# A change to a kernel

A Trainium2 kernel in Tile. Each change is traced through the code before it is run; then its result is given, and at the end why.

## The inputs

From the reference program:

~~~python
D_MODEL = 2048
BATCH = 1
SEQ = 256
DEPTH = 1
MIX_WIDTH = D_MODEL
DIFF_WIDTH = MIX_WIDTH // 2
MLA_WIDTH = MIX_WIDTH - DIFF_WIDTH
DIFF_HEAD_DIM = 64
DIFF_V_DIM = 2 * DIFF_HEAD_DIM
DIFF_HEADS = DIFF_WIDTH // DIFF_V_DIM
DIFF_ROT_DIM = DIFF_HEAD_DIM // 4
ROPE_THETA = 500000.0
LAMBDA_INIT_STD = 0.1
MLA_V_DIM = 128
MLA_HEADS = MLA_WIDTH // MLA_V_DIM
MLA_NOPE_DIM = 128
MLA_ROPE_DIM = 64
MLA_ROPE_THETA = 10000.0
Q_LORA_RANK = D_MODEL // 4
KV_LORA_RANK = D_MODEL // 8
D_FF = 4 * D_MODEL
Q_BLOCK = 128
NORM_EPS = 1e-6
N_MOD = 6
DIFF_Q_COLS = DIFF_HEADS * 2 * DIFF_HEAD_DIM
DIFF_K_COLS = DIFF_HEADS * 2 * DIFF_HEAD_DIM
DIFF_V_COLS = DIFF_HEADS * DIFF_V_DIM
IN_COLS = DIFF_Q_COLS + DIFF_K_COLS + DIFF_V_COLS + Q_LORA_RANK + KV_LORA_RANK + MLA_ROPE_DIM
HEAD_DIM = 64
A_Q_HEADS = 12
A_KV_HEADS = 4
A_GROUP = A_Q_HEADS // A_KV_HEADS
WINDOW = 128
BLOCK = 128
B_HEADS = 12
C_HEADS = 4
C_HEAD_DIM = 128
MEM_TOKENS = 256
N_BRANCHES = 3
EPS = 1e-6
def setup_inputs(seed=0):
    out = dict(first_inputs(seed))
    for name, value in second_inputs(seed + 1).items():
        if name != "x":
            out[name + "_2"] = value
    return out
def setup_inputs(seed=0):
    import zlib
    import numpy as np
    out = dict(_drawn_inputs(seed))
    spreads = {}
    factors = {'g_norm_mix': 8.0,
     'lambda_q1': 46.634,
     'lambda_k1': 64.0,
     'lambda_q2': 8.0,
     'lambda_k2': 8.0,
     'g_diff_sub': 7.286,
     'g_q_a': 8.0,
     'g_kv_a': 8.0,
     'g_norm_ffn': 3.498,
     'g_final': 2.795,
     'norm_gain_2': 7.348,
     'mem_norm_gain_2': 8.0,
     'q_gain_a_2': 8.0,
     'k_gain_a_2': 8.0,
     'sinks_a_2': 64.0,
     'q_gain_b_2': 8.0,
     'k_gain_b_2': 8.0,
     'q_gain_c_2': 8.0,
     'k_gain_c_2': 8.0}
    for name, (base, spread) in spreads.items():
        noise = np.random.default_rng([zlib.crc32(name.encode()), seed]).standard_normal(out[name].shape)
        drawn = base * np.exp(spread * noise) if base else spread * noise
        out[name] = __import__('jax').numpy.asarray(drawn.astype(out[name].dtype))
    for name, factor in factors.items():
        out[name] = (out[name] * factor).astype(out[name].dtype)
    return out
~~~

## The kernel

This version passes the check below. Parts that the changes do not touch are left out, as marked.

~~~python
import math
from contextlib import ExitStack
import numpy as np
import concourse.bass as bass
import concourse.tile as tile
from concourse import mybir
from concourse._compat import with_exitstack
F32 = mybir.dt.float32
F32R = mybir.dt.float32r
I32 = mybir.dt.int32
AF = mybir.ActivationFunctionType
ALU = mybir.AluOpType
AX = mybir.AxisListType
P = 128
T = 256
D = 2048
KT = D // P
EPS = 1e-6
BIG = 1e30
LAMBDA_INIT = 0.8 - 0.6 * float(np.exp(-0.3 * 0))
MLA_H, DIFF_H = 8, 8
A_ORDER = [0, 3, 1, 4, 2, 5, 6, 9, 7, 10, 8, 11]
NG = 4
GK = KT // NG
W_IN_STRIPS = [(512, 2), (320, 2)] + [(512, 2)] * 6
W2_STRIPS = [(512, 2), (512, 2), (268, 2), (512, 2), (512, 2), (512, 2), (384, 2), (384, 2), (512, 2)]
SMALL = {}
_off = 0
for _n, _w in [
    ("c", 16), ("g_mix", 16), ("g_ffn", 16), ("g_final", 16), ("g_norm2", 16), ("g_mem", 16),
    ("b_ada", 96), ("g_q_a", 4), ("g_kv_a", 2), ("g_diff", 1), ("qga", 1), ("kga", 1), ("qgb", 1),
    ("kgb", 1), ("qgc", 1), ("kgc", 1), ("sinks", 12), ("b_forget", 12), ("lam", 256),
]:
    SMALL[_n] = (_off, _w)
    _off += _w
NSMALL = _off
CONST = {}
_off = 0
for _n, _w in [("ident", 128), ("inv", 40), ("tri", 128), ("rel", 384), ("mask", 384)]:
    CONST[_n] = (_off, _w)
    _off += _w
NCONST = _off
def slopes():
    return [float(np.float32(2.0) ** np.float32(-8.0 * h / 12.0)) for h in range(1, 13)]
@with_exitstack
def block_kernel(ctx: ExitStack, tc: tile.TileContext, I: dict, out: bass.AP):
    nc = tc.nc
    PSUM = bass.MemoryType.PSUM
    R = dict(inn=1.2, inn3=0.0, lat=0.8, att=1.3, out=1.1, out2=1.1, mk=1.0, ff1=0.5, ff2=0.5)
    B = dict(raw=5, mraw=4, hi=4, lo=4, u=47, tmp=5, mm=3, sc=2, tp=2, o=1)
    A = dict(memp=1, outp=3, mla=1.0, diff=0.8, a=0.7, b=0.6, fly=8, pl=(0, 2, 3, 5, 6), n1=64, gr=(4, 4, 4, 4), pn=8, pl2=1, ahead=0, mp=8, fm=4, y1=2, y2=1, ml=2, m1=1, wl=6, ya=1, yb=1, yf=1)
    cp = ctx.enter_context(tc.tile_pool(name="cp", bufs=1))
    ring = ctx.enter_context(tc.tile_pool(name="ring", bufs=1))
    up = ctx.enter_context(tc.tile_pool(name="up", bufs=1))
    tp = ctx.enter_context(tc.tile_pool(name="tp", bufs=1))
    pp = ctx.enter_context(tc.tile_pool(name="pp", bufs=1, space=PSUM))
    ctx.enter_context(tc.manual_schedule())
    uid = [0]
    def nm(s):
        uid[0] += 1
        return f"{s}_{uid[0]}"
    def U(shape=(P, 512), dt=F32, s="u"):
        return up.tile(list(shape), dt, tag="u", bufs=B["u"], name=nm(s))
    def small(w, s="s"):
        return tp.tile([P, w], F32, tag="small", bufs=11, name=nm(s), padded_shape=[P, 40])
    def tmp(shape=(P, 256), s="t"):
        return tp.tile(list(shape), F32, tag="tmp", bufs=B["tmp"], name=nm(s))
    def bank(tag):
        return pp.tile([P, 512], F32, tag=tag, bufs=B[tag], name=nm(tag))
    consts = cp.tile([P, CONST["tri"][0]], F32, name="consts")
    late = []
    smalls = cp.tile([P, NSMALL], F32, name="smalls")
    posi = cp.tile([P, 2], I32, name="posi")
    nc.sync.dma_start(smalls, I["smalls"])
    nc.sync.dma_start(posi, I["pos"])
    nc.sync.dma_start(consts, I["consts"][:, 0:CONST["tri"][0]])
    xT = cp.tile([P, KT, T], F32, name="xT")
    for q in range(4):
        nc.sync.dma_start(xT[:, 4 * q:4 * q + 4, :], I["xT"][q].rearrange("p (k t) -> p k t", t=T))
    def C(n):
        o, w = CONST[n]
        if o < CONST["tri"][0]:
            return consts[:, o:o + w]
        o -= CONST["tri"][0]
        return late[0][:, o:o + w]
    def S(n, i=None):
        o, w = SMALL[n]
        return smalls[:, o:o + w] if i is None else smalls[:, o + i:o + i + 1]
    ident = C("ident")
    ones = cp.tile([P, P], F32, name="ones")
    nc.gpsimd.memset(ones, 1.0)
    neghalf = cp.tile([P, 32], F32, name="neghalf")
    nc.gpsimd.memset(neghalf, -0.5)
    def act(out_, in_, func=AF.Copy, **kw):
        return nc.scalar.activation(out_, in_, func, **kw)
    def ts(out_, in_, s1, op0, s2=None, op1=None, eng=None, **kw):
        eng = eng or nc.vector
        if op1 is None:
            return eng.tensor_scalar(out_, in_, s1, None, op0, **kw)
        return eng.tensor_scalar(out_, in_, s1, s2, op0, op1, **kw)
    def tt(out_, a, b, op, eng=None):
        return (eng or nc.vector).tensor_tensor(out_, a, b, op)
    def stt(out_, a, s, b, op0, op1, eng=None):
        return (eng or nc.vector).scalar_tensor_tensor(out_, a, s, b, op0, op1)
    def f(ap):
        return ap.bitcast(F32)
    def split(act_t, v):
        act(act_t[:, 0:T], v)
        tt(act_t[:, T:2 * T], v, f(act_t[:, 0:T]), ALU.subtract)
    def mm(o, a, b, start, stop, **kw):
        return nc.tensor.matmul(o, a, b, start=start, stop=stop, **kw)
    def tr(o, i):
        return nc.tensor.transpose(o, i, ident)
    main = []
    plan = []
    at = dict(dma=0, rdy=0, take=0)
    raws, ready = {}, {}
    slot = [0]
    waiting = []
    heads, flying = [], []
    pace = dict(mod=1.0, head=0.0, until=10**6)
    credit = dict(mod=0.0, head=0.0)
    def prefetch():
        while at["rdy"] < min(len(plan), at["take"] + B["hi"]):
            load()
            src, w, plain = plan[at["rdy"]]
            raw = raws[at["rdy"]]
            if plain:
                ready[at["rdy"]] = raw, None
            else:
                hi = ring.tile([P, 1024], F32R, tag="hi", bufs=B["hi"], name=nm("hi"))
                act(hi[:, :w], raw[:, :w])
                lo = ring.tile([P, 1024], F32R, tag="lo", bufs=B["lo"], name=nm("lo"))
                tt(lo[:, :w], raw[:, :w], f(hi[:, :w]), ALU.subtract)
                ready[at["rdy"]] = hi, lo
                raws.pop(at["rdy"])
            at["rdy"] += 1
        load()
    def load():
        while at["dma"] < len(plan) and len(raws) < B["raw"]:
            src, w, _ = plan[at["dma"]]
            raw = ring.tile([P, 1024], F32, tag="raw", bufs=B["raw"], name=nm("raw"))
            nc.sync.dma_start(raw[:, :w], src)
            raws[at["dma"]] = raw
            at["dma"] += 1
    def take():
        r = ready.pop(at["take"])
        raws.pop(at["take"], None)
        at["take"] += 1
        return r
    def later(n, fn):
        waiting.append((slot[0] + n, fn))
    def end_slot():
        slot[0] += 1
        due = [w for w in waiting if w[0] <= slot[0]]
        for w in due:
            waiting.remove(w)
            w[1]()
        for g in list(flying):
            if next(g, None) is None:
                flying.remove(g)
        if heads and len(flying) < A["fly"]:
            credit["head"] = min(credit["head"] + pace["head"], 2.0)
            while heads and credit["head"] >= 1.0:
                credit["head"] -= 1.0
                g = heads.pop(0)
                if next(g, None) is not None:
                    flying.append(g)
        credit["mod"] += pace["mod"]
        while credit["mod"] >= 1.0:
            credit["mod"] -= 1.0
            if gat["step"] < pace["until"]:
                mod_step()
    def idle(n):
        for _ in range(n):
            end_slot()
    def drain():
        while waiting or heads or flying:
            end_slot()
    def land():
        while heads or flying:
            end_slot()
    def do(fn, *a):
        main.append((None, lambda: fn(*a)))
    def run():
        for chunks, g in main:
            if chunks:
                plan.extend(chunks)
        for chunks, g in main:
            if not chunks:
                g()
                continue
            it = g()
            for _ in chunks:
                prefetch()
                next(it)
                end_slot()
    def at_pace(**kw):
        do(lambda: pace.update(kw))
    def ws(srcs, acts, evac, comb=False, plain=()):
        w = 1024
        def body():
            ps = bank("mm")
            n = len(srcs) * (w // P)
            k = 0
            for c in range(len(srcs)):
                hi, lo = take()
                for j in range(w // P):
                    if c in plain:
                        mm(ps[:, 0:T], hi[:, j * P:(j + 1) * P], acts.plain(k), k == 0, k == n - 1)
                        k += 1
                        continue
                    ws_mm(ps, hi[:, j * P:(j + 1) * P], lo[:, j * P:(j + 1) * P], acts[k], k == 0, k == n - 1, comb)
                    k += 1
                if c == len(srcs) - 1:
                    evac(ps)
                yield 1
        main.append(([(s, w, c in plain) for c, s in enumerate(srcs)], body))
    def ws_mm(ps, wh, wl, a, start, stop, comb):
        if comb:
            mm(ps[:, 0:T], wh, a[:, 0:T], start, False)
            mm(ps[:, 0:T], wh, a[:, T:2 * T], False, False)
            mm(ps[:, 0:T], wl, a[:, 0:T], False, stop)
        else:
            mm(ps[:, 0:2 * T], wh, a, start, stop)
            mm(ps[:, 0:T], wl, a[:, 0:T], False, stop, skip_group_check=True)
    def xs(srcs, kpc, n, acts, evac, plain=()):
        def body():
# ... lines 229 to 231 left out
            for c in range(len(srcs)):
# ... lines 233 to 237 left out
                for j in range(0 if c in plain else kpc):
                    wh, wl = hi[:, j * n:(j + 1) * n], lo[:, j * n:(j + 1) * n]
                    a = acts[k]
                    for t in range(2):
                        ah, al = a[:, t * P:(t + 1) * P], a[:, T + t * P:T + (t + 1) * P]
                        mm(ps[t][:, :n], ah, wh, k == 0, False)
                        mm(ps[t][:, :n], ah, wl, False, False)
                        mm(ps[t][:, :n], al, wh, False, k == last)
                    k += 1
# ... lines 247 to 250 left out
    def halves(ps, out_):
        t = tmp(s="hv")
        act(t, ps[:, T:2 * T])
        tt(out_, ps[:, 0:T], t, ALU.add)
    def rsqrt(out_, ssq, n, w):
        ts(out_, ssq, 1.0 / n, ALU.mult, EPS, ALU.add, eng=nc.gpsimd)
        tt(out_, out_, neghalf[:, :w], ALU.pow, eng=nc.gpsimd)
    def sums(accs):
        ps = bank("tp")
        for t in range(2):
            for i, a in enumerate(accs):
                mm(ps[:, t:t + 1], a[:, t * P:(t + 1) * P], ones[:, 0:1], i == 0, i == len(accs) - 1)
        o = cp.tile([P, 2], F32, name=nm("cols"))
        nc.vector.tensor_copy(o, ps[:, 0:2])
        return o
    def rstd_cols(accs, n=D):
        o = sums(accs)
        rsqrt(o, o, n, 2)
        return o
    def bcast(cols):
        ps = bank("tp")
        for t in range(2):
            mm(ps[:, t * P:(t + 1) * P], cols[:, t:t + 1].to_broadcast([P, P]), ident, True, True)
        o = tp.tile([P, T], F32, tag="rstdb", bufs=2, name=nm("rstdb"))
        act(o, ps[:, :T])
        return o
    silu = cp.tile([P, 16], F32, name="silu")
# ... lines 278 to 281 left out
    silu_row = cp.tile([P, D], F32, tag="late", bufs=1, name="silu_row")
# ... lines 283 to 287 left out
    mod = cp.tile([P, 96], F32, name="mod")
    amod = cp.tile([P, 32], F32, name="amod")
    gsteps = []
    gat = dict(dma=0, step=0)
    graw = {}
    mods, gates = {}, {}
    B0 = SMALL["b_ada"][0]
    GROUPS = [[(sum(sizes[:i]), n) for i, n in enumerate(sizes)] for sizes in (A["gr"], (4, 4, 4, 4))]
    NG = len(GROUPS[0])
    def mod_pair(which, g, gain):
        k0, n = GROUPS[which][g]
        b = 48 * which + k0
        def fin():
            o1 = SMALL[gain][0] + k0
            a = amod[:, 16 * which + k0:16 * which + k0 + n]
            stt(a, mod[:, b + 16:b + 16 + n], 1.0, smalls[:, o1:o1 + n], ALU.add, ALU.mult)
            mods[which, g] = mod[:, b:b + n], a
            if which == 0:
                hacts[g] = mod_acts(0, g, (n - 2, n - 1))
        cols = [b + i for i in range(n)] + [b + 16 + i for i in range(n)]
        gsteps.extend((c, h, fin if (c, h) == (cols[-1], 1) else None) for c in cols for h in range(2))
    def mod_gate(which):
        b = 48 * which + 32
        def fin():
            gates[which] = mod[:, b:b + 16]
        gsteps.extend((b + i, h, fin if (i, h) == (15, 1) else None) for i in range(16) for h in range(2))
    def mod_load():
        while gat["dma"] < min(gat["limit"], gat["step"] + B["mraw"]):
            raw = ring.tile([P, 1024], F32, tag="mraw", bufs=B["mraw"], name=nm("mraw"))
            c, h, _ = gsteps[gat["dma"]]
            nc.sync.dma_start(raw, I["wada"][c, h])
            graw[gat["dma"]] = raw
            gat["dma"] += 1
# ... lines 321 to 325 left out
        raw = graw.pop(i)
# ... lines 327 to 334 left out
    def need(d, key):
        while key not in d:
            mod_step()
        return d[key]
# ... lines 339 to 344 left out
    def qk_norm(o, w, d):
        nh = w // d
        sq = U(s="sq")
        act(sq[:, :w], o[:, :w], AF.Square)
        ss = small(nh)
        o3 = o[:, :w].rearrange("p (h d) -> p h d", d=d)
        def norm():
            nc.vector.tensor_reduce(ss, sq[:, :w].rearrange("p (h d) -> p h d", d=d), AX.X, ALU.add)
            rsqrt(ss, ss, d, nh)
        later(2, norm)
        later(3, lambda: tt(o3, o3, ss.unsqueeze(2).to_broadcast([P, nh, d]), ALU.mult))
    def to_fm(srcs, c0, gain):
        ps = bank("tp")
        for b in range(2):
            for t in range(2):
                tr(ps[:, b * T + t * P:b * T + (t + 1) * P], srcs[t][:, c0 + b * P:c0 + (b + 1) * P])
        o = U(s="fm")
        if gain is None:
            act(o, ps)
        else:
            act(o, ps, AF.Copy, scale=gain)
        return o
    def sq_acc(acc, src, first):
        sq = U(s="sq2")
        act(sq, src, AF.Square)
        if first:
            tt(acc, sq[:, 0:T], sq[:, T:2 * T], ALU.add, eng=nc.gpsimd)
        else:
            tt(acc, acc, sq[:, 0:T], ALU.add, eng=nc.gpsimd)
            tt(acc, acc, sq[:, T:2 * T], ALU.add, eng=nc.gpsimd)
    plains = {}
    def mod_acts(which, g, keep=()):
# ... lines 377 to 382 left out
        for j in range(n):
            o.append(U(dt=F32R, s="hact"))
            act(o[j][:, 0:T], t[j], AF.Identity, bias=sh[:, j:j + 1])
            if j in keep:
                if j == keep[0]:
                    pl = U(s="plain")
                plains[g, j] = pl[:, (j % 2) * T:(j % 2) * T + T]
                act(plains[g, j], t[j], AF.Identity, bias=sh[:, j:j + 1])
        for j in range(n):
            stt(o[j][:, T:], t[j], sh[:, j:j + 1], f(o[j][:, 0:T]), ALU.add, ALU.subtract)
        return o
    posf = cp.tile([P, 2], F32, name="posf")
    cosT = cp.tile([P, 2, 40], F32, name="cosT")
    sinT = cp.tile([P, 2, 40], F32, name="sinT")
    lam = cp.tile([P, 1], F32, name="lam")
    gdiff = cp.tile([P, 1], F32, name="gdiff")
    def tables():
        gp = nc.gpsimd
        gp.tensor_copy(posf, posi)
        TWO_PI = 2.0 * math.pi
# ... lines 403 to 405 left out
        MAGIC = 1.5 * 2**23
        PIF = 3.1415925
# ... lines 408 to 422 left out
    def sines():
        for tab in (sinT, cosT):
            act(tab, tab, AF.Sin)
    def lambdas():
        le = small(2)
        o0, _ = SMALL["lam"]
        for i in range(2):
            lp = tmp((P, 64))
            tt(lp, smalls[:, o0 + 128 * i:o0 + 128 * i + 64], smalls[:, o0 + 128 * i + 64:o0 + 128 * i + 128], ALU.mult)
            nc.vector.tensor_reduce(le[:, i:i + 1], lp, AX.X, ALU.add)
        act(le, le, AF.Exp)
        tt(lam, le[:, 1:2], le[:, 0:1], ALU.subtract)
        ts(lam, lam, -LAMBDA_INIT, ALU.add)
        ts(gdiff, S("g_diff"), 1.0 - LAMBDA_INIT, ALU.mult)
# ... lines 437 to 452 left out
    PLAIN = [(g, s) for g in range(NG) for s in A["pl"] if g < NG - 1 or s < 2]
    class Late:
        def __init__(self, fn, plain=None):
            self.fn = fn
            self.fp = plain
        def __getitem__(self, i):
            return self.fn()[i]
        def plain(self, i):
            return self.fp(i)
    def in_strip(g, s):
# ... lines 463 to 465 left out
        def evac(ps):
            for t in range(2):
                if g == 0:
                    proj[s, t] = U(s="proj")
                    act(proj[s, t][:, :n], ps[t][:, :n])
                elif (2 * s + t) * A["pn"] % 16 < A["pn"]:
                    p = U(s="part")
                    act(p[:, :n], ps[t][:, :n])
                    later(A["pl2"], lambda p=p, t=t: tt(proj[s, t][:, :n], p[:, :n], proj[s, t][:, :n], ALU.add, eng=nc.gpsimd))
                else:
                    tt(proj[s, t][:, :n], ps[t][:, :n], proj[s, t][:, :n], ALU.add)
# ... lines 477 to 481 left out
    def x_norm():
# ... lines 483 to 494 left out
        rx = cp.tile([P, 2], F32, name="rx")
# ... lines 496 to 512 left out
    for g in range(NG):
        do(lambda g=g: need(hacts, g))
        if g == NG - 1:
            at_pace(mod=R["inn3"], until=10**6)
        else:
            k0, n = GROUPS[0][g + 1]
            at_pace(mod=R["inn"] * n / GROUPS[0][g][1], until=4 * (k0 + n) + A["ahead"])
        for s in range(8 if g < NG - 1 else 2):
            in_strip(g, s)
    cqs = cp.tile([P, 4], F32, name="cqs")
# ... lines 523 to 540 left out
    def lat_act(s, k, gcol):
        ps = bank("tp")
        for t in range(2):
            tr(ps[:, t * P:(t + 1) * P], proj[s, t][:, k * P:(k + 1) * P])
        a = U(dt=F32R, s="lact")
        act(a[:, 0:T], ps[:, :T], AF.Copy, scale=gcol)
        stt(a[:, T:], ps[:, :T], gcol, f(a[:, 0:T]), ALU.mult, ALU.subtract)
        return a
    ckv, cq = [], []
    def lat_acts():
        later(4, lambda: cq.extend(lat_act(0, k, S("g_q_a", k)) for k in range(2)))
        later(5, lambda: cq.extend(lat_act(0, k, S("g_q_a", k)) for k in range(2, 4)))
        later(6, lambda: ckv.extend(lat_act(1, k, S("g_kv_a", k)) for k in range(2)))
        later(7, rope_keys)
    def rope_keys():
        ps = bank("tp")
        for t in range(2):
            tr(ps[:, t * P:(t + 1) * P], krd[t])
        krT[0] = U((P, T), s="krT")
        act(krT[0], ps[:, :T])
    qr, qrT, vm = [], [], []
    qnT, knT = {}, {}
    def qr_evac(ps):
        for t in range(2):
            o = U(s="qr")
            act(o, ps[t])
            rope(o.rearrange("p (h d) -> p h d", d=64), 8, 32, t, 0, nc.vector)
            qr.append(o)
# ... lines 569 to 583 left out
    def kn_chunk(h2):
        lat_chunk(I["wkvb_k"][h2], knT, ckv, 4 * h2, 2)
    def qn_chunk(h2):
        lat_chunk(I["wqb_n"][h2], qnT, cq, 2 * h2, 4)
    def v_chunk(s):
        def evac(ps):
            vs = []
            for t in range(2):
                o = U(s="vm")
                act(o, ps[t])
                vs.append(o)
            vm.append(vs)
        xs([I["wkvb_v"][s]], 2, 512, ckv, evac)
    def maxes(sc, scale):
        m = small(2)
        nc.vector.tensor_reduce(m, sc.rearrange("p (q k) -> p q k", k=T), AX.X, ALU.max, negate=True)
        ts(m, m, scale, ALU.mult)
        return m
    def exps(sc, scale, m):
        e = U(s="e")
        sm = small(2)
        for q in range(2):
            act(e[:, q * T:(q + 1) * T], sc[:, q * T:(q + 1) * T], AF.Exp, scale=scale, bias=m[:, q:q + 1],
                accum_out=sm[:, q:q + 1])
        return e, sm
    def pT(e):
        ps = bank("tp")
        for k in range(2):
            for q in range(2):
                tr(ps[:, k * T + q * P:k * T + (q + 1) * P], e[:, q * T + k * P:q * T + (k + 1) * P])
        o = U(s="pT")
        act(o, ps)
        return o
    def full_att(parts, scale, v, vc, done):
# ... lines 618 to 626 left out
        for q in range(2):
            ts(e[:, q * T:(q + 1) * T], e[:, q * T:(q + 1) * T], r[:, q:q + 1], ALU.mult)
        for _ in range(A["yf"]):
            yield 1
        pt = pT(e)
# ... lines 632 to 641 left out
        def done(o):
            a = U(dt=F32R, s="mix")
            t = tmp(s="om")
            act(t, o[:, :T])
            act(a[:, 0:T], t)
            def low():
                tt(a[:, T:], t, f(a[:, 0:T]), ALU.subtract)
                mix[8 + h] = a
            later(1, low)
        yield from full_att([(qnT[h], knT[h]), (qr_, krT[0][r0:r0 + 64, :])], 192 ** -0.5, vm[h // 4], (h % 4) * P, done)
    dqT, dkT = {}, {}
    def diff_rope(s):
        for t in range(2):
            rope(proj[s, t].rearrange("p (h d) -> p h d", d=64), 8, 8, t, 32, nc.gpsimd)
    def diff_fm(s):
        dst, h0 = (dqT, 4 * (s - 2)) if s < 4 else (dkT, 4 * (s - 4))
        for b in range(2):
            o = to_fm([proj[s, 0], proj[s, 1]], 256 * b, None)
            for i in range(2):
                dst[h0 + 2 * b + i] = o[:, i * T:(i + 1) * T]
    def diff_head(h):
# ... lines 663 to 675 left out
        for q in range(2):
            sl = slice(q * T, (q + 1) * T)
            ts(e0[:, sl], e0[:, sl], r0[:, q:q + 1], ALU.mult)
            stt(e0[:, sl], e1[:, sl], r1[:, q:q + 1], e0[:, sl], ALU.mult, ALU.add)
        for _ in range(A["y1"]):
            yield 1
        pt = pT(e0)
# ... lines 683 to 698 left out
        for q in range(2):
            ts(o[:, q * P:(q + 1) * P], o[:, q * P:(q + 1) * P], ss[:, q:q + 1], ALU.mult)
        for _ in range(A["y2"]):
            yield 1
        ps = bank("tp")
# ... lines 704 to 709 left out
        p = mixp[h // 2][:, (h % 2) * T:(h % 2) * T + T]
        act(p, ps[:, :T], AF.Copy, scale=gdiff)
        def low():
            tt(a[:, T:], p, f(a[:, 0:T]), ALU.subtract)
            mix[h] = a
        later(1, low)
    def resid(ps, gate, k):
        stt(xT[:, k, :], ps[:, 0:T], gate[:, k:k + 1], xT[:, k, :], ALU.mult, ALU.add)
        stt(xT[:, k, :], ps[:, T:2 * T], gate[:, k:k + 1], xT[:, k, :], ALU.mult, ALU.add)
    def sumsq(accs, src, k, scale=None):
        kw = {} if scale is None else {"scale": scale}
        if k in (0, KT - 1):
            accs.append(tp.tile([P, T], F32, tag="accs", bufs=3, name=nm("acc")))
            act(accs[-1], src, AF.Square, **kw)
        else:
            t = tmp(s="sqs")
            act(t, src, AF.Square, **kw)
            tt(accs[0], accs[0], t, ALU.add, eng=nc.gpsimd)
    macts, memr = [], []
    memacc = cp.tile([P, T], F32, name="memacc")
    def mem_prep():
        raws_ = {}
        first = not memr
        macts.clear()
        if first and A["memp"]:
            for q in range(9):
                if q < 8:
                    raws_[q] = U(s="mem")
                    nc.sync.dma_start(raws_[q], I["memT"][q])
                if q:
                    raw = raws_[q - 1]
                    sq_acc(memacc, raw, q == 1)
                    for j in range(2):
                        act(raw[:, j * T:(j + 1) * T], raw[:, j * T:(j + 1) * T], AF.Copy,
                            scale=S("g_mem", 2 * q - 2 + j))
                        macts.append(raw[:, j * T:(j + 1) * T])
                yield 1
            return
        n = A["ml"]
        for q in range(9 + n):
            if q < 8:
                raws_[q] = U(s="mem")
                nc.sync.dma_start(raws_[q], I["memT"][q])
            if n <= q < 8 + n:
                for j in range(2):
                    a = U(dt=F32R, s="mact")
                    act(a[:, 0:T], raws_[q - n][:, j * T:(j + 1) * T], AF.Copy, scale=S("g_mem", 2 * (q - n) + j))
                    macts.append(a)
                if first:
                    sq_acc(memacc, raws_[q - n], q == n)
            if q > n:
                raw = raws_.pop(q - n - 1)
                for j in range(2):
                    k = 2 * (q - n - 1) + j
                    stt(macts[k][:, T:], raw[:, j * T:(j + 1) * T], S("g_mem", k), f(macts[k][:, 0:T]), ALU.mult,
                        ALU.subtract)
            yield 1
    mkT, mv = [], []
    def mem_strip(s):
        def evac(ps):
            kn = []
            for t in range(2):
                o = U(s="mkv")
                act(o, ps[t], AF.Copy, scale=memr[0][:, t:t + 1])
                if s == 0:
                    kn.append(o)
                    qk_norm(o, 512, P)
                else:
                    mv.append(o)
            if s == 0:
                later(7, lambda: mkT.extend([to_fm(kn, 0, S("kgc")), to_fm(kn, 256, S("kgc"))]))
        xs([I["wmem"][s, i] for i in range(8)], 2, 512, Late(lambda: macts, lambda k: macts[k]), evac,
           range(8) if s == 0 and A["memp"] else ())
    do(lat_norm)
    at_pace(mod=R["lat"])
    do(lat_acts)
    for s in (2, 4, 6):
        in_strip(NG - 1, s)
    do(lambda: [diff_rope(s) for s in (2, 4)])
    xs([I["wqb_r"][i] for i in range(2)], 2, 512, cq, qr_evac)
    kn_chunk(0)
    qn_chunk(0)
    v_chunk(0)
    do(lambda: qrT.extend([to_fm(qr, 0, None), to_fm(qr, 256, None)]))
    do(lambda: heads.extend([mla_head(h) for h in range(8)]))
    at_pace(head=A["mla"], mod=R["att"])
    qn_chunk(1)
    kn_chunk(1)
    do(diff_fm, 2)
    qn_chunk(2)
    v_chunk(1)
    do(diff_fm, 4)
    qn_chunk(3)
    do(lambda: heads.extend([diff_head(h) for h in range(4)]))
    in_strip(NG - 1, 3)
    do(lambda: later(2, lambda: diff_rope(3)))
    in_strip(NG - 1, 5)
    do(lambda: later(2, lambda: diff_rope(5)))
    do(lambda: later(A["fm"], lambda: diff_fm(3)))
    do(lambda: later(A["fm"] + 1, lambda: diff_fm(5)))
    in_strip(NG - 1, 7)
    do(lambda: later(A["fm"] + 1, lambda: heads.extend([diff_head(h) for h in range(4, 8)])))
    at_pace(head=A["diff"], mod=R["out"])
    half = {}
    def wait_heads(n):
        while sum(m is None for m in mix[8:]) > 0:
            end_slot()
    do(wait_heads, 0)
    def store_half(nb):
        def evac(ps):
            if nb % 2 == 0:
                half[nb // 2] = U(s="half")
            act(half[nb // 2][:, (nb % 2) * T:(nb % 2) * T + T], ps[:, :T])
        return evac
    for nb in range(16):
        if nb == A["mp"]:
            do(lambda: heads.append(mem_prep()))
        ws([I["wout"][nb, 1]], Late(lambda: mix[8:]), store_half(nb), True)
    do(drain)
    do(need, gates, 0)
    at_pace(mod=R["out2"])
    if A["mp"] > 15:
        do(lambda: heads.append(mem_prep()))
    at_pace(head=1.0)
    acc1 = []
    def add_half(nb):
        def evac(ps):
            h = half[nb // 2][:, (nb % 2) * T:(nb % 2) * T + T]
            tt(h, ps[:, :T], h, ALU.add)
            stt(xT[:, nb, :], h, gates[0][:, nb:nb + 1], xT[:, nb, :], ALU.mult, ALU.add)
            later(1 if nb == KT - 1 else 2, lambda: sumsq(acc1, xT[:, nb, :], nb))
        return evac
    for nb in range(16):
        ws([I["wout"][nb, 0]], Late(lambda: mix, lambda k: mixp[k // 2][:, (k % 2) * T:(k % 2) * T + T]), add_half(nb), True,
           (0,) if A["outp"] and nb % A["outp"] == A["outp"] - 1 else ())
    facts = []
    def f_acts(gs):
        for g in gs:
            need(mods, (1, g))
            facts.extend(mod_acts(1, g))
    def ff_norm():
        r = rstd_cols(acc1)
        def fin():
            rb[0] = bcast(r)
            later(1, lambda: f_acts([0, 1]))
        later(1, fin)
    do(lambda: later(2, ff_norm))
    do(lambda: later(4, lambda: memr.append(rstd_cols([memacc]))))
    at_pace(mod=R["mk"])
    mem_strip(0)
    def wait_facts(n):
        while len(facts) < n:
            end_slot()
    do(wait_facts, 8)
    at_pace(mod=R["ff1"])
    hid = {}
    def hid_at(i):
        return hid[i // 2][:, (i % 2) * T:(i % 2) * T + T]
    def ff1_half(i):
        def evac(ps):
            if i % 2 == 0:
                hid[i // 2] = U(s="hid")
            act(hid_at(i), ps[:, 0:T])
        ws([I["wff1"][i, 0]], facts, evac, True)
    def ff1_rest(i, full):
        def evac(ps):
            if full and i % 2 == 0:
                hid[i // 2] = U(s="hid")
            h = hid_at(i)
            if full:
                act(h, ps[:, 0:T], AF.Relu)
                act(h, h, AF.Square)
                return
            tt(h, ps[:, 0:T], h, ALU.add)
            def relu2():
                act(h, h, AF.Relu)
                act(h, h, AF.Square)
            later(2, relu2)
        if full:
            ws([I["wff1"][i, 0], I["wff1"][i, 1]], facts, evac, True)
        else:
            ws([I["wff1"][i, 1]], Late(lambda: facts[8:]), evac, True)
    N1 = A["n1"]
    for i in range(N1):
        if i == N1 - 1:
            do(f_acts, [2, 3])
        ff1_half(i)
    for i in range(64):
        ff1_rest(i, i >= N1)
    do(need, gates, 1)
    def late_consts():
        late.append(cp.tile([P, NCONST - CONST["tri"][0]], F32, tag="late", bufs=1, name="late", padded_shape=[P, D]))
        nc.sync.dma_start(late[0], I["consts"][:, CONST["tri"][0]:])
    do(late_consts)
    aa = {}
    def ff_acts(q, ks):
        for k in ks:
            a = U(dt=F32R, s="ffa")
            split(a, hid_at(16 * q + k))
            aa[q, k] = a
    gg = cp.tile([P, 16], F32, name="gg")
    acc1b, acc2 = [], []
    do(lambda: tt(gg, S("g_final"), S("g_norm2"), ALU.mult))
    at_pace(head=0.5)
    do(ff_acts, 0, range(16))
    for q in range(4):
        for nb in range(16):
            def evac(ps, q=q, nb=nb):
                resid(ps, gates[1], nb)
                if q == 3:
                    def squares():
                        sumsq(acc1b, xT[:, nb, :], nb)
                        sumsq(acc2, xT[:, nb, :], nb, S("g_final", nb))
                    later(2, lambda: mk_hn(nb))
                    later(2, squares)
            if q < 3 and nb == 13:
                do(ff_acts, q + 1, range(6))
            ws([I["wff2"][q, nb, 0], I["wff2"][q, nb, 1]], Late(lambda q=q: [aa[q, k] for k in range(16)]), evac)
        if q < 3:
            do(ff_acts, q + 1, range(6, 16))
    hn, rbs = [], []
    r2 = cp.tile([P, 2], F32, name="r2")
    def mk_hn(k):
        a = U(dt=F32R, s="hn")
        act(a[:, 0:T], xT[:, k, :], AF.Copy, scale=gg[:, k:k + 1])
        hn.append(a)
        later(2, lambda: stt(a[:, T:], xT[:, k, :], gg[:, k:k + 1], f(a[:, 0:T]), ALU.mult, ALU.subtract))
    def norm2():
        r1, s2 = rstd_cols(acc1b), sums(acc2)
        tt(r2, s2, r1, ALU.mult)
        tt(r2, r2, r1, ALU.mult)
        rsqrt(r2, r2, D, 2)
        tt(r2, r2, r1, ALU.mult)
        later(2, lambda: rbs.extend([bcast(r1), bcast(r2)]))
    def x2_block(k):
        stt(xT[:, k, :], xT[:, k, :], S("g_final", k), rbs[0], ALU.mult, ALU.mult)
    do(lambda: later(4, norm2))
    def strip2(s, evac):
        n, kpc = W2_STRIPS[s]
        key, i = {512: ("w2a", [0, 1, 3, 4, 5, 8]), 268: ("w2b", [2]), 384: ("w2c", [6, 7])}[n]
        i = i.index(s)
        xs([I[key][i, c] for c in range(8)], kpc, n, hn, evac)
    def win_norm(s, d, fms):
        def evac(ps):
            qn = [U(s="qn"), U(s="qn")]
            for t in range(2):
                act(qn[t], ps[t], AF.Copy, scale=r2[:, t:t + 1])
            for t in range(2):
                qk_norm(qn[t], 512, d)
            later(A["wl"] if s == 1 else 5, lambda: [dst.append(to_fm(qn, c, g)) for dst, c, g in fms])
        strip2(s, evac)
    qaT, kaT, qcT, qbT, kbT = [], [], [], [], []
    va = []
    fb = cp.tile([P, 2, 12], F32, name="fb")
    lf = cp.tile([P, 2, 12], F32, name="lf")
    cq8 = cp.tile([P, 2, 12], F32, name="cq8")
    ckT = cp.tile([12, T], F32, name="ckT")
    SEG = ((0, P), (P, 3 * P))
    SL = slopes()
    sc64 = 64 ** -0.5
    def va_evac(ps):
        vv = U(s="va")
        for t in range(2):
            va.append(vv[:, t * T:(t + 1) * T])
            act(va[t], ps[t][:, :256], AF.Copy, scale=r2[:, t:t + 1])
            stt(fb[:, t, :], ps[t][:, 256:268], r2[:, t:t + 1], S("b_forget"), ALU.mult, ALU.add)
    win_norm(0, 64, [(qaT, 0, S("qga")), (qaT, 256, S("qga"))])
    if A["m1"]:
        do(lambda: heads.append(mem_prep()))
        at_pace(head=1.0)
    win_norm(1, 64, [(qaT, 0, S("qga")), (kaT, 256, S("kga"))])
    if not A["m1"]:
        do(lambda: heads.append(mem_prep()))
        at_pace(head=1.0)
    strip2(2, va_evac)
    win_norm(8, P, [(qcT, 0, S("qgc")), (qcT, 256, S("qgc"))])
    yo = {}
    pair_o = {}
    def tri_rest(e, v, vc, h, done):
        ps = bank("tp")
        for b in range(3):
            tr(ps[:, b * P:(b + 1) * P], e[:, b * P:(b + 1) * P])
        pt = U(s="pt3")
        act(pt[:, 0:3 * P], ps[:, 0:3 * P])
        yield 1
        i = h % 2
        if i == 0:
            pair_o[0] = bank("o")
        o, r0 = pair_o[0], 64 * i
        mm(o[r0:r0 + 64, 0:T], v[0][:, vc:vc + 64], pt[:, 0:T], True, True)
        mm(o[r0:r0 + 64, P:T], v[1][:, vc:vc + 64], pt[:, T:3 * P], False, True, skip_group_check=True)
        if i:
            done(o)
    def y_tile(b):
        if b // 2 not in yo:
            yo[b // 2] = U(s="yo")
        return yo[b // 2][:, (b % 2) * T:(b % 2) * T + T]
    def a_head(n):
        pr, r0 = n // 2, 64 * (n % 2)
        h = A_ORDER[n]
        qT = qaT[pr // 2][r0:r0 + 64, (pr % 2) * T:(pr % 2) * T + T]
        kb = (h // 3) // 2
        sc = bank("sc")
        mm(sc[:, 0:P], qT[:, 0:P], kaT[0][r0:r0 + 64, kb * T:kb * T + P], True, True)
        mm(sc[:, P:3 * P], qT[:, P:T], kaT[0][r0:r0 + 64, kb * T:kb * T + T], True, True)
        e = U(s="ea")
        stt(e[:, 0:3 * P], C("rel"), -SL[h] / sc64, sc[:, 0:3 * P], ALU.mult, ALU.add)
        m, sm, sk = small(2), small(2), small(2)
        for q, (a0, a1) in enumerate(SEG):
            nc.vector.tensor_reduce(m[:, q:q + 1], e[:, a0:a1], AX.X, ALU.max)
        ts(m, m, sc64, ALU.mult, S("sinks", h), ALU.max)
        ts(sk, m, -1.0, ALU.mult, S("sinks", h), ALU.add)
        ts(m, m, -1.0, ALU.mult)
        yield 1
        for q, (a0, a1) in enumerate(SEG):
            act(e[:, a0:a1], e[:, a0:a1], AF.Exp, scale=sc64, bias=m[:, q:q + 1], accum_out=sm[:, q:q + 1])
        act(sk, sk, AF.Exp)
        yield 1
        tt(sm, sm, sk, ALU.add)
        nc.vector.reciprocal(sm, sm)
        for q, (a0, a1) in enumerate(SEG):
            ts(e[:, a0:a1], e[:, a0:a1], sm[:, q:q + 1], ALU.mult)
        yield 1
        for _ in range(A["ya"]):
            yield 1
        yield from tri_rest(e, va, (h // 3) * 64, n, lambda o: act(y_tile(pr), o[:, :T]))
    def c_head(h):
        sl = slice((h % 2) * T, (h % 2) * T + T)
        yield from full_att([(qcT[h // 2][:, sl], mkT[h // 2][:, sl])], P ** -0.5, mv, h * P,
                            lambda o: act(y_tile(12 + h), o[:, :T]))
    def forget():
        fbf, lff = fb.rearrange("p t h -> p (t h)"), lf.rearrange("p t h -> p (t h)")
        u, w, l = small(24), small(24), small(24)
        stt(u, fbf, -1.0, fbf, ALU.mult, ALU.min)
        act(u, u, AF.Exp)
        ts(w, u, 1.0, ALU.add)
        act(l, w, AF.Ln)
        stt(u, w, -1.0, u, ALU.add, ALU.subtract)
        nc.vector.reciprocal(w, w)
        tt(u, u, w, ALU.mult)
        tt(l, l, u, ALU.subtract)
        stt(lff, fbf, 0.0, l, ALU.min, ALU.subtract)
    def forget2():
        tri = C("tri")
        ps = bank("tp")
        mm(ps[:, 0:12], tri, lf[:, 0, :], True, True)
        mm(ps[:, 16:28], ones, lf[:, 0, :], True, False)
        mm(ps[:, 16:28], tri, lf[:, 1, :], False, True)
        for t in range(2):
            ts(cq8[:, t, :], ps[:, 16 * t:16 * t + 12], 1.0 / sc64, ALU.mult)
        ps = bank("tp")
        mm(ps[:12, 0:P], lf[:, 0, :], tri, True, True)
        mm(ps[:12, P:T], lf[:, 0, :], ones, True, False)
        mm(ps[:12, P:T], lf[:, 1, :], tri, False, True)
        ts(ckT, ps[:12, 0:T], -1.0 / sc64, ALU.mult)
    vb = [[], []]
    def b_head(h):
        pr, r0 = h // 2, 64 * (h % 2)
        qT = qbT[pr // 2][r0:r0 + 64, (pr % 2) * T:(pr % 2) * T + T]
        kT = kbT[pr // 2][r0:r0 + 64, (pr % 2) * T:(pr % 2) * T + T]
        sc = bank("sc")
        sel = consts[0:12, h:h + 1].to_broadcast([12, P])
        mm(sc[:, 0:P], qT[:, 0:P], kT[:, 0:P], True, False)
        mm(sc[:, 0:P], sel, ckT[:, 0:P], False, True)
        mm(sc[:, P:3 * P], qT[:, P:T], kT, True, False)
        mm(sc[:, P:3 * P], sel, ckT, False, True)
        e = U(s="eb")
        m, sm = small(2), small(2)
        for q, (a0, a1) in enumerate(SEG):
            stt(e[:, a0:a1], sc[:, a0:a1], cq8[:, q, h:h + 1], C("mask")[:, a0:a1], ALU.add, ALU.add)
            nc.vector.tensor_reduce(m[:, q:q + 1], e[:, a0:a1], AX.X, ALU.max)
        ts(m, m, -sc64, ALU.mult)
        yield 1
        for q, (a0, a1) in enumerate(SEG):
            act(e[:, a0:a1], e[:, a0:a1], AF.Exp, scale=sc64, bias=m[:, q:q + 1], accum_out=sm[:, q:q + 1])
        yield 1
        nc.vector.reciprocal(sm, sm)
        for q, (a0, a1) in enumerate(SEG):
            ts(e[:, a0:a1], e[:, a0:a1], sm[:, q:q + 1], ALU.mult)
        yield 1
        for _ in range(A["yb"]):
            yield 1
        yield from tri_rest(e, vb[h // 6], (h % 6) * 64, h, lambda o: act(y_tile(6 + pr), o[:, :T]))
    at_pace(head=A["a"])
    do(forget)
    do(lambda: later(6, lambda: heads.extend([a_head(n) for n in range(12)] + [c_head(h) for h in range(4)])))
    mem_strip(1)
    do(lambda: later(3, forget2))
    win_norm(3, 64, [(qbT, 0, S("qgb")), (qbT, 256, S("qgb"))])
    win_norm(4, 64, [(qbT, 0, S("qgb")), (kbT, 256, S("kgb"))])
    win_norm(5, 64, [(kbT, 0, S("kgb")), (kbT, 256, S("kgb"))])
    for s in range(2):
        def evac(ps, s=s):
            for t in range(2):
                o = U(s="vb")
                act(o[:, :384], ps[t][:, :384], AF.Copy, scale=r2[:, t:t + 1])
                vb[s].append(o)
        strip2(6 + s, evac)
    do(lambda: heads.extend([b_head(h) for h in range(12)]))
    at_pace(head=A["b"])
    zt, ya = {}, {}
    def y_acts(b):
        z, y = zt[b], yo[b]
        tt(y, y, z, ALU.mult)
        a = []
        def high():
            for i in range(2):
                a.append(U(dt=F32R, s="ya"))
                act(a[i][:, 0:T], y[:, i * T:(i + 1) * T])
        def low():
            for i in range(2):
                tt(a[i][:, T:], y[:, i * T:(i + 1) * T], f(a[i][:, 0:T]), ALU.subtract)
                ya[2 * b + i] = a[i]
        later(2, lambda: act(z, z, AF.Sigmoid))
        later(3, lambda: tt(y, y, z, ALU.mult))
        later(4, high)
        later(5, low)
    for n, nb in enumerate(list(range(6)) + list(range(12, 16)) + list(range(6, 12))):
        def evac(ps, nb=nb):
            if nb % 2 == 0:
                zt[nb // 2] = U(s="z")
            z = zt[nb // 2][:, (nb % 2) * T:(nb % 2) * T + T]
            halves(ps, z)
            tt(z, z, rbs[1], ALU.mult)
            if nb % 2 and not 6 <= nb < 12:
                later(2, lambda: y_acts(nb // 2))
        ws([I["wz"][nb, 0], I["wz"][nb, 1]], hn, evac)
        if n >= 12:
            do(lambda n=n: [x2_block(k) for k in range(4 * n - 48, 4 * n - 44)])
    do(land)
    do(lambda: [later(1 + i // 2, lambda i=i: y_acts(3 + i)) for i in range(3)])
    yt = []
    BR = ((0, 6), (6, 12), (12, 16))
    gs = {}
    def gate(nb, b):
        def evac(ps):
            g = tp.tile([P, T], F32, tag="g", bufs=3, name=nm("g"))
            halves(ps, g)
            tt(g, g, rbs[1], ALU.mult)
            later(2, lambda: act(g, g, AF.Sigmoid))
            gs[nb, b] = g
        ws([I["wg"][nb, b, 0], I["wg"][nb, b, 1]], hn, evac)
    def branch(nb):
        def body():
            ps = None
            for c in range(2):
                hi, lo = take()
                for k in range(8 * c, 8 * c + 8):
                    b = 0 if k < 6 else 1 if k < 12 else 2
                    k0, k1 = BR[b]
                    if k == k0:
                        ps = bank("mm")
                    j = (k % 8) * P
                    ws_mm(ps, hi[:, j:j + P], lo[:, j:j + P], ya[k], k == k0, k == k1 - 1, False)
                    if k == k1 - 1:
                        u = tmp(s="ub")
                        halves(ps, u)
                        tt(gs[nb, b], gs[nb, b], u, ALU.mult)
                        if b:
                            tt(gs[nb, 0], gs[nb, 0], gs[nb, b], ALU.add)
                if c:
                    a = U(dt=F32R, s="yt")
                    split(a, gs[nb, 0])
                    yt.append(a)
                yield 1
        main.append(([(I["wbr"][nb, c], 1024, False) for c in range(2)], body))
    for nb in range(16):
        for b in range(3):
            gate(nb, b)
        branch(nb)
    for nb in range(16):
        def evac(ps, nb=nb):
            o = tmp(s="out")
            tt(o, ps[:, 0:T], xT[:, nb, :], ALU.add)
            tt(o, ps[:, T:2 * T], o, ALU.add)
            nc.sync.dma_start(out[nb], o)
        ws([I["wout2"][nb, 0], I["wout2"][nb, 1]], yt, evac)
    run()
def _ws(w):
    k, n = w.shape
    kc = min(8, k // P)
    return np.ascontiguousarray(
        w.reshape(k // (kc * P), kc, P, n // P, P).transpose(3, 0, 2, 1, 4).reshape(n // P, k // (kc * P), P, kc * P))
def _xs(w, n, kpc):
    k, nn = w.shape
    return np.ascontiguousarray(
        w.reshape(k // (kpc * P), kpc, P, nn // n, n).transpose(3, 0, 2, 1, 4).reshape(nn // n, k // (kpc * P), P, kpc * n))
def _cols(v):
    return np.asarray(v).reshape(-1, P).T
def _rep(v):
    v = np.asarray(v).reshape(1, -1)
    return np.broadcast_to(v, (P, v.shape[1]))
def _fm(x, n):
    return np.ascontiguousarray(x.T.reshape(KT // n, n, P, T).transpose(0, 2, 1, 3).reshape(KT // n, P, n * T))
def _constants():
    c = np.zeros((P, NCONST), np.float32)
    def put(n, v):
        o, w = CONST[n]
        c[:, o:o + w] = v
    put("ident", np.eye(P))
    i = np.arange(P)
    put("tri", (i[:, None] <= i[None, :]))
    d = (i[:, None] - i[None, :]).astype(np.float32)
    cur = np.where(d >= 0, d, BIG)
    prev = np.where(d + P < P, d + P, BIG)
    put("rel", np.concatenate([cur, prev, cur], 1))
    m = np.where(d >= 0, 0.0, -BIG)
    put("mask", np.concatenate([m, np.zeros_like(m), m], 1))
    f32 = np.float32
    def inv(dim, theta):
        e = np.arange(0, dim, 2, dtype=f32) / f32(dim)
        return (f32(1.0) / np.power(f32(theta), e).astype(f32)).astype(f32)
    put("inv", np.concatenate([inv(64, 10000.0), inv(16, 500000.0)])[None, :])
    return c
def pack(i):
    g = {k: np.asarray(v) for k, v in i.items()}
    A = {}
    sm = np.zeros((P, NSMALL), np.float32)
    def put(n, v):
        o, w = SMALL[n]
        sm[:, o:o + w] = v
    put("c", _cols(g["c"][0]))
    put("g_mix", _cols(g["g_norm_mix"][0]))
    put("g_ffn", _cols(g["g_norm_ffn"][0]))
    put("g_final", _cols(g["g_final"]))
    put("g_norm2", _cols(g["norm_gain_2"][0]))
    put("g_mem", _cols(g["mem_norm_gain_2"][0]))
    put("b_ada", _cols(g["b_ada"][0]))
    put("g_q_a", _cols(g["g_q_a"][0]))
    put("g_kv_a", _cols(g["g_kv_a"][0]))
    put("g_diff", _cols(g["g_diff_sub"][0]))
    for n, s in (("qga", "q_gain_a_2"), ("kga", "k_gain_a_2"), ("qgb", "q_gain_b_2"), ("kgb", "k_gain_b_2")):
        put(n, np.concatenate([g[s][0], g[s][0]])[:, None])
    put("qgc", _cols(g["q_gain_c_2"][0]))
    put("kgc", _cols(g["k_gain_c_2"][0]))
    put("sinks", _rep(g["sinks_a_2"][0]))
    put("b_forget", _rep(g["b_forget_2"][0]))
    put("lam", _rep(np.concatenate([g[n][0] for n in ("lambda_q1", "lambda_k1", "lambda_q2", "lambda_k2")])))
# ... lines 1248 to 1273 left out
    def perm(w, axis):
        s = list(w.shape)
        s[axis:axis + 1] = [12, 64]
        return np.take(w.reshape(s), A_ORDER, axis=axis).reshape(w.shape)
# ... lines 1278 to 1285 left out
def build(shapes):
    import concourse.bacc as bacc
    nc = bacc.Bacc("TRN2", target_bir_lowering=False, num_devices=1)
    I = {}
    for n, (shape, dt) in shapes.items():
        I[n] = nc.dram_tensor(f"in_{n}", shape, dt, kind="ExternalInput").ap()
    out = nc.dram_tensor("out", (16, P, T), F32, kind="ExternalOutput").ap()
    with tile.TileContext(nc) as tc:
        block_kernel(tc, I, out)
    return nc
def kernel(**inputs):
    from concourse.bass_utils import run_bass_kernel_spmd
    A = pack(inputs)
    nc = build({n: (a.shape, mybir.dt.from_np(a.dtype)) for n, a in A.items()})
    r = run_bass_kernel_spmd(nc, [{f"in_{n}": a for n, a in A.items()}], core_ids=[0])
    o = r.results[0]["out"]
    return np.ascontiguousarray(o.reshape(D, T).T).reshape(1, T, D)
~~~

## The check

Each version is built for the chip and then run in the instruction-level simulator with its race detector on. The run must end, and the outputs must be finite and agree with the reference within bounds. A version can fail by a data race, a semaphore race, a deadlock, NaN or inf, wrong values, a read of memory that it has not written, or a refusal by the build. The simulator fills memory that was never written with NaN and refuses most reads of bytes that still belong to an earlier tile. Tile gives a tile its slot at its first write; tiles of one tag take their slots in the order in which the code first writes them, while other ready work may be reordered; a deadlock over slots is found when the kernel is built.

## Change 1, to the kernel above

~~~diff
--- before.py
+++ after.py
@@ -46,9 +46,9 @@
 def block_kernel(ctx: ExitStack, tc: tile.TileContext, I: dict, out: bass.AP):
     nc = tc.nc
     PSUM = bass.MemoryType.PSUM
-    R = dict(inn=1.2, inn3=0.0, lat=0.8, att=1.3, out=1.1, out2=1.1, mk=1.0, ff1=0.5, ff2=0.5)
+    R = dict(inn=1.2, inn3=0.0, lat=0.8, att=1.3, out=1.1, out2=1.0, mk=0.4, ff1=0.5, ff2=0.5)
     B = dict(raw=5, mraw=4, hi=4, lo=4, u=47, tmp=5, mm=3, sc=2, tp=2, o=1)
-    A = dict(memp=1, outp=3, mla=1.0, diff=0.8, a=0.7, b=0.6, fly=8, pl=(0, 2, 3, 5, 6), n1=64, gr=(4, 4, 4, 4), pn=8, pl2=1, ahead=0, mp=8, fm=4, y1=2, y2=1, ml=2, m1=1, wl=6, ya=1, yb=1, yf=1)
+    A = dict(memp=0, outp=3, mla=1.0, diff=0.8, a=0.7, b=0.6, fly=8, pl=(0, 2, 3, 5, 6), n1=64, gr=(4, 4, 4, 4), pn=8, pl2=1, ahead=0, mp=6, fm=4, y1=2, y2=1, ml=2, m1=1, wl=6, ya=1, yb=1, yf=1, mv0=1, f2=3, fa=5)
     cp = ctx.enter_context(tc.tile_pool(name="cp", bufs=1))
     ring = ctx.enter_context(tc.tile_pool(name="ring", bufs=1))
     up = ctx.enter_context(tc.tile_pool(name="up", bufs=1))
@@ -857,6 +857,8 @@
     do(lambda: later(4, lambda: memr.append(rstd_cols([memacc]))))
     at_pace(mod=R["mk"])
     mem_strip(0)
+    if A["mv0"]:
+        mem_strip(1)
     def wait_facts(n):
         while len(facts) < n:
             end_slot()
@@ -923,10 +925,10 @@
                     later(2, lambda: mk_hn(nb))
                     later(2, squares)
             if q < 3 and nb == 13:
-                do(ff_acts, q + 1, range(6))
+                do(ff_acts, q + 1, range(A["fa"]))
             ws([I["wff2"][q, nb, 0], I["wff2"][q, nb, 1]], Late(lambda q=q: [aa[q, k] for k in range(16)]), evac)
         if q < 3:
-            do(ff_acts, q + 1, range(6, 16))
+            do(ff_acts, q + 1, range(A["fa"], 16))
     hn, rbs = [], []
     r2 = cp.tile([P, 2], F32, name="r2")
     def mk_hn(k):
@@ -974,11 +976,13 @@
             act(va[t], ps[t][:, :256], AF.Copy, scale=r2[:, t:t + 1])
             stt(fb[:, t, :], ps[t][:, 256:268], r2[:, t:t + 1], S("b_forget"), ALU.mult, ALU.add)
     win_norm(0, 64, [(qaT, 0, S("qga")), (qaT, 256, S("qga"))])
-    if A["m1"]:
+    if A["mv0"]:
+        at_pace(head=1.0)
+    elif A["m1"]:
         do(lambda: heads.append(mem_prep()))
         at_pace(head=1.0)
     win_norm(1, 64, [(qaT, 0, S("qga")), (kaT, 256, S("kga"))])
-    if not A["m1"]:
+    if not A["m1"] and not A["mv0"]:
         do(lambda: heads.append(mem_prep()))
         at_pace(head=1.0)
     strip2(2, va_evac)
@@ -1093,8 +1097,9 @@
     at_pace(head=A["a"])
     do(forget)
     do(lambda: later(6, lambda: heads.extend([a_head(n) for n in range(12)] + [c_head(h) for h in range(4)])))
-    mem_strip(1)
-    do(lambda: later(3, forget2))
+    if not A["mv0"]:
+        mem_strip(1)
+    do(lambda: later(A["f2"], forget2))
     win_norm(3, 64, [(qbT, 0, S("qgb")), (qbT, 256, S("qgb"))])
     win_norm(4, 64, [(qbT, 0, S("qgb")), (kbT, 256, S("kgb"))])
     win_norm(5, 64, [(kbT, 0, S("kgb")), (kbT, 256, S("kgb"))])
~~~

### Trace

1. The diff, hunk by hunk.
   - Hunk 1: pacing `out2` 1.1 to 1.0 and `mk` 1.0 to 0.4; `memp=0`, `mp=6`; new keys `mv0=1`, `f2=3`, `fa=5`.
   - Hunk 2: `mem_strip(1)` directly after `mem_strip(0)` (tags "u", "mm", hi/lo rings).
   - Hunk 3: `range(6)` becomes `range(5)`, and the rest `range(5, 16)` (tag "u").
   - Hunk 4: the second `mem_prep` is gone; `at_pace(head=1.0)` stays.
   - Hunk 5: the late `mem_strip(1)` is gone; `forget2` stays at a delay of 3.

2. `mem_prep` with `memp=0`. `first and A["memp"]` is false, so the split path runs with n=2 over q=0..10.
   - q=0 and 1 only load.
   - q=2 makes macts 0 and 1 from raw 0 and calls `sq_acc(memacc, raws_[0], True)`.
   - q=3 pops raw 0 and writes the low halves of macts 0 and 1.
   - q=9 makes macts 14 and 15 from raw 7; q=10 pops raw 7 and finishes their low halves.

   All 16 tiles get both halves. Is `first` still true? `memr` is filled only by the `later(4, ...)` after the second wout loop, so it is empty here and `memacc` is written. `do(drain)` runs all heads out before that loop.

3. `mem_strip(0)` without plain chunks. Its last argument is now `()`, so `hi, lo` are ring tiles and `acts[k]` is an F32R [P,512] tile. `xs` reads `a[:, t*P:...]` and `a[:, T+t*P:...]`, the high and low halves that step 2 wrote. Lines 229-237 of `xs` are partly left out, but the non-plain path is the one strip 1 already used with split macts. Source chunks (8, with kpc 2) cover k=0..15. Shapes agree.

4. `mem_strip(1)` moved. Who writes `memr[0]`? The `later(4)` is queued before strip 0, whose evac comes at its eighth chunk, so both strips find it. Does anything clear `macts` between the strips? Only `mem_prep` does, and no second one is queued. `mkT` is extended seven slots after strip 0's evac, inside strip 1's eight slots. `mv` gets exactly two tiles, t=0 and 1, before any `c_head`. No name is read unset.

5. Slots of "u" during `mem_prep`, 47 available. Near its end mix can hold 16, mixp 4 and half 8, so 28.
   - q=7: 12 macts, raws 4..7, one `sq2`: 28+17=45.
   - q=8: 14 macts, raws 5..7, one `sq2`: 46.
   - q=9: 16 macts, raws 6 and 7, one `sq2`: 47.

   The sum reaches the limit but does not exceed it. Could a diff head still hold tiles? It is queued before `mem_prep` in `heads` or nearby; at 0.8 heads a slot, q=9 falls about at the drain, when the four late heads are mostly through. A head still running has not yet made its own mix tile, which offsets part of what it holds. Most of `diff_head` is left out, so this margin cannot be closed exactly; no printed line exceeds it.

6. Slots after the second wout loop. mix, mixp and half have had their last reads. Live: macts 16, facts 8, then mkv and sq temporaries, well under 47.

7. Slots in ff1. `hid` grows to 32, with facts 8, mkT 2 and now mv 2: 44. At i=63 `f_acts([2, 3])` asks for 8 more, 52 in all. Can this stall for ever? Tiles 45, 46 and 47 fit; the fourth of group 2 makes ACT wait for the first eight facts, last read by `ff1_half(63)` on TensorE. Does that matmul need anything queued behind the stalled ACT instruction? Its weights were converted by `prefetch` at earlier chunks (`at["take"] + B["hi"]`, four ahead). Its "mm" bank is the one `ff1_half(60)` used, whose evac was emitted earlier. It reads facts 0..7 only. So TensorE proceeds, frees eight slots, and five are needed.

8. Could group 3's `need` put TensorE work in front of chunk 63 that depends on the stalled ACT? That takes unfinished mod steps. Steps required after the first 64: gate 32 plus 64, so 96 if the gate sits between them. Slots by then, counted from printed chunks: 11 at 0.8, 11 at 1.3, 16 at 1.1, 32 at 1.0, 16 at 0.4, 63 at 0.5: 8.8+14.3+17.6+32+6.4+31.5 is about 110, idle slots excluded. The slower pacing still covers 96, so `need` returns at once. `mod_step` and the queueing lines are partly left out, so the order of the groups is taken from the uses.

9. Slots in ff2. The first `ff_acts(0, range(16))` frees one hid tile per two splits: 24 hid, 16 aa, 4 kept, 44. At q=0, nb=13, five more are made: 45, 46, hid freed 45, 46, 47, freed 46, 47. The fifth lands on 47. The old six would have made 48, which explains `fa=5`. The remaining eleven come after nb=15's matmuls were issued; those need no later ACT work, and they release aa[0]. q=1 has 8 fewer hid tiles. At q=3 hid is used up and the hn tiles fit.
   - `range(5)` and `range(5, 16)` together cover every k, so `aa[q, k]` exists for all sixteen.

10. Window part. hn 16, qaT 3, kaT 1, va 1, qcT 2, mkT 2, mv 2 make 27 when the a-heads start; the 16 macts that used to be live here are gone, so pressure is lower at the start. `forget2` reads `lf`, which `forget` writes in program order three slots earlier, and `C("tri")` from `late`, loaded before ff2. `a_head` inputs came from strips at least eight chunks back.

11. `pair_o` order with 8 fewer slots. b-heads are appended 40 chunks after the a-heads' queueing point; 16 heads at 0.7 start within about 23 slots after slot 6, so b does not enter between an a pair, and `heads` is FIFO. The "o" bank is therefore shared as before. The small tiles see the same steady head rate; `mem_strip(1)` contributed none of them.

12. Weighing. No misindexed tile, missing writer or illegal operand appears. A fault, if any, would be a slot deadlock on tag "u", most likely in the `mem_prep` overlap of step 5 or the stall of step 7. The riskiest new occupancy is mv beside 32 hid tiles; it is closed by `ff1_half(63)` reading only the old facts with weights already prefetched, and by `fa=5` holding ff2 at 47. A pass is forecast.

Verdict before the run: it passes the check (chance of passing: 80 in 100).

### Result

The version passed the check.

## Why change 1 passed

A near version deadlocked:

~~~text
DeadlockException: Deadlock detected!
Tile raw_1805_9787 (needed by I-9788, InstDMACopy from kernel.py::143) is waiting for a slot of tag 'raw' of pool 'ring' (bufs=5); all of that tag's slots are held by raw_1782_9651, raw_1785_9675, raw_1789_9698, raw_1792_9722, raw_1796_9745.
[cut]
~~~

From that version to this one:

~~~diff
--- before.py
+++ after.py
@@ -47,7 +47,7 @@
     nc = tc.nc
     PSUM = bass.MemoryType.PSUM
-    R = dict(inn=1.2, inn3=0.0, lat=0.8, att=1.3, out=1.1, out2=1.0, mk=1.0, ff1=0.5, ff2=0.5)
+    R = dict(inn=1.2, inn3=0.0, lat=0.8, att=1.3, out=1.1, out2=1.0, mk=0.4, ff1=0.5, ff2=0.5)
     B = dict(raw=5, mraw=4, hi=4, lo=4, u=47, tmp=5, mm=3, sc=2, tp=2, o=1)
-    A = dict(memp=0, outp=3, mla=1.0, diff=0.8, a=0.7, b=0.6, fly=8, pl=(0, 2, 3, 5, 6), n1=64, gr=(4, 4, 4, 4), pn=8, pl2=1, ahead=0, mp=6, fm=4, y1=2, y2=1, ml=2, m1=1, wl=6, ya=1, yb=1, yf=1, mv0=1, f2=3)
+    A = dict(memp=0, outp=3, mla=1.0, diff=0.8, a=0.7, b=0.6, fly=8, pl=(0, 2, 3, 5, 6), n1=64, gr=(4, 4, 4, 4), pn=8, pl2=1, ahead=0, mp=6, fm=4, y1=2, y2=1, ml=2, m1=1, wl=6, ya=1, yb=1, yf=1, mv0=1, f2=3, fa=5)
     cp = ctx.enter_context(tc.tile_pool(name="cp", bufs=1))
     ring = ctx.enter_context(tc.tile_pool(name="ring", bufs=1))
@@ -926,8 +926,8 @@
                     later(2, squares)
             if q < 3 and nb == 13:
-                do(ff_acts, q + 1, range(6))
+                do(ff_acts, q + 1, range(A["fa"]))
             ws([I["wff2"][q, nb, 0], I["wff2"][q, nb, 1]], Late(lambda q=q: [aa[q, k] for k in range(16)]), evac)
         if q < 3:
-            do(ff_acts, q + 1, range(6, 16))
+            do(ff_acts, q + 1, range(A["fa"], 16))
     hn, rbs = [], []
     r2 = cp.tile([P, 2], F32, name="r2")
~~~

The tightest point is the early `ff_acts` at `nb == 13` of `q == 0`. Before it "u" holds 24 hid tiles, 16 `aa[0, k]`, 2 mkT and, since strip 1 moved forward, 2 mv: 44. One hid tile is freed for each two splits, so the peaks run 45, 46, 46, 47, 47. A sixth would need 48 of `u=47`. `range(A["fa"])` with `fa=5` stops there. The other eleven come after the sixteenth output block, whose weights are already converted and whose matmuls free `aa[0, k]`.

The near version's sixth `act(act_t[:, 0:T], v)` has no slot. Only the last block's matmuls release `aa[0, k]`. At that moment three chunks are converted: both of block 13 and the first of block 14. The next conversion, `act(hi[:, :w], raw[:, :w])`, sits behind the stalled instruction on ScalarE, whose instructions `tc.manual_schedule()` keeps in the order in which the kernel wrote them.

So raw_1782 is never freed and raw_1805 waits. The names agree: two-chunk blocks step by 3 and 4; from raw_1796 to raw_1805 the step is 9, that is hi, lo, raw and six `ffa` tiles. `mk` only paces modulation steps and plays no part. The old kernel took six because mv was not yet live: peak 46.

On a chip. No chip run of this version is shown, and a pass in the simulator leaves that open.

The trace in hindsight. Step 9 decided it: 44 tiles, the fifth on 47, "The old six would have made 48". A recount gives the same. It did not spell out why waiting there is fatal: the later weight conversions sit behind the stall on ScalarE. Step 8 holds a false count: each block of the second `wout` loop takes one chunk (`ws([I["wout"][nb, 0]], ...)`), so that loop gives 16 slots at 1.0, not 32. The printed chunks then pay for about 95 steps, not 110, which is just short of the 96 needed; but the step also left out the idle slots, such as those of `do(drain)` after the first loop, and the `need` calls of `f_acts([0, 1])`, which bring the count to at least 64 early in the `mk` phase, so that 96 is covered even without idle slots. Step 12 ranks the ff1 stall as riskiest; the near message points to ff2 instead. Step 5 left its 47 open because `diff_head` is cut, and step 8 guessed the order of the modulation groups; the clean build settles that no deadlock over slots arises in either.

To carry over. When a change keeps tiles alive longer under a shared tag, recount that tag's peak at every burst of new tiles. If a burst can overflow, check whether the work that frees a slot needs an instruction queued behind the stalled one on the same engine.
